# A change to a kernel

A Trainium2 kernel in raw Bass for eight cores. Each change is traced through the code before it is run; then its result is given, and at the end why.

## The reference

~~~python
import math
import jax
import jax.numpy as jnp
from jax import lax
D_MODEL = 1024
BATCH = 4
SEQ = 8192
DEPTH = 1
D_MIX = D_MODEL
D_CONV = D_MIX // 2
CONV_GROUPS = 8
CONV_GROUP_DIM = D_CONV // CONV_GROUPS
CONV_K_MIX = 3
DN_HEADS = 4
DN_HEAD_DIM = (D_MIX - D_CONV) // DN_HEADS
DN_QK = DN_HEADS * DN_HEAD_DIM
DN_V = DN_HEADS * DN_HEAD_DIM
CONV_K_QKV = 4
CHUNK = 64
FFN_HIDDEN = ((8 * D_MODEL // 3 + 255) // 256) * 256
N_MOD = 6
EPS = 1e-6
P_IN = 3 * D_CONV + 2 * DN_QK + 2 * DN_V + 2 * DN_HEADS
def rms_norm(x, gain, eps=EPS):
    x32 = x.astype(jnp.float32)
    y = x32 * lax.rsqrt(jnp.mean(x32 * x32, axis=-1, keepdims=True) + eps)
    return y.astype(x.dtype) * gain
def l2_normalize(x, eps=EPS):
    x32 = x.astype(jnp.float32)
    return (x32 * lax.rsqrt(jnp.sum(x32 * x32, axis=-1, keepdims=True) + eps)).astype(x.dtype)
def adaln(x, gain, shift, scale):
    return rms_norm(x, gain) * (1 + scale[:, None, :]) + shift[:, None, :]
def causal_depthwise_conv(u, w):
    k = w.shape[0]
    s = u.shape[1]
    up = jnp.pad(u, ((0, 0), (k - 1, 0), (0, 0)))
    out = up[:, 0:s] * w[0]
    for j in range(1, k):
        out = out + up[:, j:j + s] * w[j]
    return out
def chunked_gated_delta_rule(q, k, v, g, beta):
    out_dtype = v.dtype
    f32 = jnp.float32
    b, h, t, dk = q.shape
    dv = v.shape[-1]
    n = t // CHUNK
    def blocks(a):
        return a.astype(f32).reshape(b, h, n, CHUNK, *a.shape[3:])
    q = blocks(q) * (dk ** -0.5)
    k = blocks(k)
    v = blocks(v)
    beta = blocks(beta)
    g = jnp.cumsum(blocks(g), axis=-1)
    idx = jnp.arange(CHUNK)
    causal = idx[:, None] >= idx[None, :]
    strict = idx[:, None] > idx[None, :]
    decay = jnp.exp(jnp.where(causal, g[..., :, None] - g[..., None, :], -jnp.inf))
    k_beta = k * beta[..., None]
    lower = jnp.where(strict, jnp.einsum('bhncd,bhnsd->bhncs', k_beta, k) * decay, 0.0)
    tri = lower + jnp.eye(CHUNK, dtype=f32)
    rhs = jnp.concatenate([v * beta[..., None], k_beta * jnp.exp(g)[..., None]], axis=-1)
    sol = lax.linalg.triangular_solve(tri, rhs, left_side=True, lower=True, unit_diagonal=True)
    u = sol[..., :dv]
    w = sol[..., dv:]
    attn = jnp.where(causal, jnp.einsum('bhncd,bhnsd->bhncs', q, k) * decay, 0.0)
    g_last = g[..., -1]
    q_dec = q * jnp.exp(g)[..., None]
    k_dec = k * jnp.exp(g_last[..., None] - g)[..., None]
    def step(state, inp):
        attn_c, u_c, w_c, q_c, k_c, gl_c = inp
        v_new = u_c - jnp.einsum('bhck,bhkv->bhcv', w_c, state)
        o_c = jnp.einsum('bhck,bhkv->bhcv', q_c, state) + jnp.einsum('bhcs,bhsv->bhcv', attn_c, v_new)
        state = state * jnp.exp(gl_c)[..., None, None] + jnp.einsum('bhck,bhcv->bhkv', k_c, v_new)
        return state, o_c
    xs = tuple(jnp.moveaxis(a, 2, 0) for a in (attn, u, w, q_dec, k_dec, g_last))
    s0 = jnp.zeros((b, h, dk, dv), f32)
    _, o = lax.scan(step, s0, xs)
    o = jnp.moveaxis(o, 0, 2).reshape(b, h, t, dv)
    return o.astype(out_dtype)
def setup_inputs(seed: int = 0) -> dict:
    key = jax.random.key(seed)
    ks = jax.random.split(key, 20)
    f32 = jnp.float32
    L, D = DEPTH, D_MODEL
    def normal(k, shape, scale):
        return jax.random.normal(k, shape, f32) * scale
    dt = jnp.exp(jax.random.uniform(ks[12], (L, DN_HEADS), f32) * (math.log(0.1) - math.log(0.001)) + math.log(0.001))
    return {
        'x': normal(ks[0], (BATCH, SEQ, D), 1.0),
        'c': normal(ks[1], (BATCH, D), 1.0),
        'w_ada': normal(ks[2], (L, D, N_MOD * D), 0.5 * D ** -0.5),
        'b_ada': normal(ks[3], (L, N_MOD * D), 0.02),
        'w_ada_final': normal(ks[4], (D, 2 * D), 0.5 * D ** -0.5),
        'b_ada_final': normal(ks[5], (2 * D,), 0.02),
        'g_norm_mix': 1.0 + normal(ks[6], (L, D), 0.1),
        'g_norm_ffn': 1.0 + normal(ks[7], (L, D), 0.1),
        'g_norm_final': 1.0 + normal(ks[8], (D,), 0.1),
        'w_in': normal(ks[9], (L, D, P_IN), D ** -0.5),
        'conv_w_mix': normal(ks[10], (L, CONV_K_MIX, D_CONV), CONV_K_MIX ** -0.5),
        'conv_w_qkv': normal(ks[11], (L, CONV_K_QKV, 2 * DN_QK + DN_V), CONV_K_QKV ** -0.5),
        'a_log': jnp.log(jax.random.uniform(ks[13], (L, DN_HEADS), f32, minval=1.0, maxval=16.0)),
        'dt_bias': dt + jnp.log(-jnp.expm1(-dt)),
        'g_conv_out': 1.0 + normal(ks[14], (L, D_CONV), 0.1),
        'g_dn_out': 1.0 + normal(ks[15], (L, DN_HEAD_DIM), 0.1),
        'w_out': normal(ks[16], (L, D_MIX, D), D_MIX ** -0.5),
        'w_gate_up': normal(ks[17], (L, D, 2 * FFN_HIDDEN), D ** -0.5),
        'w_down': normal(ks[18], (L, FFN_HIDDEN, D), FFN_HIDDEN ** -0.5),
    }
def reference(x, c, w_ada, b_ada, w_ada_final, b_ada_final, g_norm_mix, g_norm_ffn, g_norm_final,
              w_in, conv_w_mix, conv_w_qkv, a_log, dt_bias, g_conv_out, g_dn_out, w_out, w_gate_up, w_down):
    b, s, _ = x.shape
    c_act = jax.nn.silu(c)
    split_at = [D_CONV, 2 * D_CONV, 3 * D_CONV,
                3 * D_CONV + DN_QK, 3 * D_CONV + 2 * DN_QK,
                3 * D_CONV + 2 * DN_QK + DN_V, 3 * D_CONV + 2 * DN_QK + 2 * DN_V,
                3 * D_CONV + 2 * DN_QK + 2 * DN_V + DN_HEADS]
    for layer in range(DEPTH):
        mod = c_act @ w_ada[layer] + b_ada[layer]
        shift_m, scale_m, gate_m, shift_f, scale_f, gate_f = jnp.split(mod, N_MOD, axis=-1)
        h = adaln(x, g_norm_mix[layer], shift_m, scale_m)
        p = h @ w_in[layer]
        gate_b, gate_c, h_conv, q, k, v, z, a, bt = jnp.split(p, split_at, axis=-1)
        ya = gate_b * causal_depthwise_conv(gate_c * h_conv, conv_w_mix[layer])
        ya = rms_norm(ya.reshape(b, s, CONV_GROUPS, CONV_GROUP_DIM),
                      g_conv_out[layer].reshape(CONV_GROUPS, CONV_GROUP_DIM)).reshape(b, s, D_CONV)
        qkv = jax.nn.silu(causal_depthwise_conv(jnp.concatenate([q, k, v], axis=-1), conv_w_qkv[layer]))
        q, k, v = jnp.split(qkv, [DN_QK, 2 * DN_QK], axis=-1)
        def heads(t):
            return t.reshape(b, s, DN_HEADS, DN_HEAD_DIM).transpose(0, 2, 1, 3)
        q = l2_normalize(heads(q))
        k = l2_normalize(heads(k))
        v = heads(v)
        beta = jax.nn.sigmoid(bt.astype(jnp.float32)).transpose(0, 2, 1)
        g_dec = (-jnp.exp(a_log[layer].astype(jnp.float32))
                 * jax.nn.softplus(a.astype(jnp.float32) + dt_bias[layer].astype(jnp.float32))).transpose(0, 2, 1)
        o = chunked_gated_delta_rule(q, k, v, g_dec, beta).transpose(0, 2, 1, 3)
        o = rms_norm(o, g_dn_out[layer]) * jax.nn.silu(z.reshape(b, s, DN_HEADS, DN_HEAD_DIM))
        yb = o.reshape(b, s, DN_V)
        y = jnp.concatenate([ya, yb], axis=-1) @ w_out[layer]
        x = x + gate_m[:, None, :] * y
        h = adaln(x, g_norm_ffn[layer], shift_f, scale_f)
        gt, up = jnp.split(h @ w_gate_up[layer], 2, axis=-1)
        x = x + gate_f[:, None, :] * ((jax.nn.silu(gt) * up) @ w_down[layer])
    shift_o, scale_o = jnp.split(c_act @ w_ada_final + b_ada_final, 2, axis=-1)
    return adaln(x, g_norm_final, shift_o, scale_o)
~~~

## The kernel

This version passes the check below. Parts that the changes do not touch are left out, as marked.

~~~python
import numpy as np
from contextlib import ExitStack
import concourse.bass as bass
import concourse.mybir as mybir
from concourse.bass_utils import run_bass_kernel_spmd
F32 = mybir.dt.float32
BF = mybir.dt.bfloat16
AF = mybir.ActivationFunctionType
ALU = mybir.AluOpType
AX = mybir.AxisListType
P = 128
D = 1024
TB = 512
NT = 4
PIN = 3592
HID = 2816
NHC = 22
# ... lines 18 to 20 left out
class Ev:
    def __init__(self, nc, es, name, known):
        self.sem = es.enter_context(nc.semaphore("s_" + name))
# ... lines 24 to 27 left out
    def tick(self, *key, by=1):
        self.n += by
        self.now[key] = self.n
        return self.sem, by
    def dma(self, *key):
        return self.tick(*key, by=16)
    def at(self, *key):
        return self.sem, (1 if self.known is None else self.known[key])
def bc(ap, n):
    return bass.AP(ap.tensor, ap.offset, [list(x) for x in ap.ap] + [[0, n]])
def bch(a2, n=4):
    return bass.AP(a2.tensor, a2.offset, [list(a2.ap[0]), [0, n], list(a2.ap[1])])
# ... lines 40 to 45 left out
def weave(*lists):
    at = [((i + 0.5) / len(a), n, i) for n, a in enumerate(lists) for i in range(len(a))]
    return [lists[n][i] for _, n, i in sorted(at)]
def emit(nblk_own, nblk_pre, known, counts):
# ... lines 50 to 83 left out
    x_v = [x_pre.rearrange("(n t p) d -> n p t d", t=NT, p=P)[i] for i in range(nblk_pre)]
    x_v += [x_own.rearrange("(n t p) d -> n p t d", t=NT, p=P)[i] for i in range(nblk_own)]
    out_v = out_d.rearrange("(n t p) d -> n p t d", t=NT, p=P)
    with ExitStack() as es:
        evs = []
        def ev(name):
            e = Ev(nc, es, name, known)
            evs.append(e)
            return e
# ... lines 93 to 98 left out
        identb = sb("identb", [P, P], BF)
        nidentb = sb("nidentb", [P, P], BF)
        onesb = sb("onesb", [P, 2], BF)
        cmb = sb("cmb", [P, 9, P], BF)
# ... lines 103 to 126 left out
        xin = sb("xin", [P, 2, D])
# ... lines 128 to 131 left out
        arena = sb("arena", [P, 28992])
# ... lines 133 to 142 left out
        X = carve(4096)
        s1 = X.rearrange("p a b -> p (a b)")
        u0 = aoff[0]
        qkvp = carve(3120, BF, 12)
        ucv = carve(1040, BF, 4)
# ... lines 148 to 153 stand in the diff
        sl = arena[:, u0 + 5632:u0 + 6656].rearrange("p (a b) -> p a b", a=2)
        kT, ktok, v, M = ([carve(1024, BF), s1[:, 1024 * i:1024 * i + 1024].bitcast(BF).rearrange("p (a b) -> p a b", a=4)]
                          for i in range(4))
        qT, W, T, Q, attn = (carve(1024, BF) for _ in range(5))
# ... lines 158 to 160 left out
        S32, Sd = carve(512), carve(512)
        Sbf = carve(256, BF)
# ... lines 163 to 168 stand in the diff
            return tile[:, c, :].rearrange("p (a b) -> p a b", a=4)
        def full(b):
            return b >= nblk_pre
# ... lines 172 to 184 left out
        const_in, cmb_in, sel_in, wab_in, kw_in, vw_in = (
            ev(n) for n in ("const_in", "cmb_in", "sel_in", "wab_in", "kw_in", "vw_in"))
        stA_in, stB_in, brow_in, gfin_in = (ev(n) for n in ("stA_in", "stB_in", "brow_in", "gfin_in"))
# ... lines 188 to 194 stand in the diff
            ev(n) for n in ("setup_dve", "setup_pool", "setup_act", "crep_dve", "fold_pool", "bc_mm", "bc_dve"))
        ssx_act, rx_pool, xs_dve, xT_mm, hT_act, hT_dve = (
            ev(n) for n in ("ssx_act", "rx_pool", "xs_dve", "xT_mm", "hT_act", "hT_dve"))
        pj_mm, pj_act, pj_dve, halo_pool = (ev(n) for n in ("pj_mm", "pj_act", "pj_dve", "halo_pool"))
        ab_mm, ck_mm, ck_act, ksq_dve, ss_mm, cv_mm, v_act, kt_mm, kt_act = (
            ev(n) for n in ("ab_mm", "ck_mm", "ck_act", "ksq_dve", "ss_mm", "cv_mm", "v_act", "kt_mm", "kt_act"))
# ... lines 201 to 208 stand in the diff
            ev(n) for n in ("o_mm", "osq_act", "os_dve", "or_pool", "on_dve", "ot_mm", "ot_act"))
        h_mm, h_act, c_mm, u_dve, uh_pool, cm_mm, cm_act, gb_mm, ya_dve, ysq_act, ys_dve, yr_pool, yn_pool = (
            ev(n) for n in ("h_mm", "h_act", "c_mm", "u_dve", "uh_pool", "cm_mm", "cm_act", "gb_mm", "ya_dve", "ysq_act",
                            "ys_dve", "yr_pool", "yn_pool"))
        z_mm, z_act, op_mm, x1_dve = (ev(n) for n in ("z_mm", "z_act", "op_mm", "x1_dve"))
        fg_mm, fu_mm, fs_act, fa_dve, fd_mm, x2_dve = (
# ... lines 215 to 281 left out
        def prep_steps(b):
            out = [("conv_k", b, 1, h) for h in range(4)]
# ... lines 284 to 296 stand in the diff
                ld = [("x_load", b, 0, tt) for tt in range(NT)]
                n = ld[:2] + [("gap",), n[0], ld[2], n[1], ld[3], ("gap",)] + n[2:]
# ... lines 299 to 306 stand in the diff
                out += [("proj", b, 0, h) for h in range(4)]
            return out + [("halo_out", b)]
        def proj_rest(b):
            out = [("z_gate", b, c) for c in range(NT)] if full(b) else []
            for j in range(4):
                out += [("proj_h", b, j), ("proj_c", b, j)]
            out += [("u_halo", b)]
            if full(b):
                for c in range(NT):
                    out += [("conv_m", b, c), ("gate_b", b, c)]
            return out
# ... lines 318 to 320 left out
        def order():
            yield ("setup",)
            yield from weave([("ada", jid) for jid in range(4)], norm_steps(0, 0)[0])
            yield ("mod_pp", 0)
            yield from norm_steps(0, 0)[1]
# ... lines 326 to 344 stand in the diff
                    continue
                p = b - 1
                ld, op = out_steps(p)
# ... lines 348 to 354 stand in the diff
            ld, op = out_steps(p)
            yield from ld + [("o_T", p, c) for c in range(NT)] + late + op
            n2, n2T = norm_steps(p, 1)
            yield from n2 + n2T + ffn_steps(p) + [("final", p, tt) for tt in range(NT)]
# ... lines 359 to 361 left out
            (0, 32), (32, 64), (64, 96), (96, 128), (128, 144), (160, 192), (192, 224), (224, 240), (256, 304), (304, 352),
            (352, 416)))
# ... lines 364 to 369 stand in the diff
            return ps[bank_of[key]][:].rearrange("p (a b) -> p a b", a=4)
        def psk(key):
            return ps[bank_of[key]]
        def pbk(key):
            return psb[bank_of[key]]
        def pe_program(pe):
# ... lines 376 to 386 left out
            def setup():
                pe.wait_ge(*setup_dve.at("id"))
# ... lines 389 to 441 left out
            def conv_k(b, t, h):
# ... lines 443 to 464 left out
            def sumsq(b):
# ... lines 466 to 477 left out
            def k_tok(b, c):
                take("n", ("kt", b, c), kt_act.at(b, c))
                for h in range(4):
                    pe.wait_ge(*ck_act.at(b, 1, h))
                    mm = pe.transpose(out=pbk(("kt", b, c))[:, h * P:(h + 1) * P], in_=kT[set_of(b)][:, h, c * P:(c + 1) * P],
                                      identity=identb[:])
                mm.then_inc(*kt_mm.tick(b, c))
            def scal1(b):
                t = take("n", ("gc", b), scd.at(b, "gl"))
# ... lines 487 to 493 stand in the diff
                    mm = pe.transpose(out=pbk(("rows", b))[0:48, i * P:(i + 1) * P],
                                      in_=split[:, i, :, :].rearrange("p a b -> p (a b)"), identity=identb[:])
                mm.then_inc(*rows_mm.tick(b))
            def decay(b, c):
# ... lines 498 to 509 left out
            def attn_(b, c):
# ... lines 511 to 521 left out
                for h in range(4):
                    pe.wait_ge(*ck_act.at(b, 0, h))
                    mm = pe.matmul(hs(t, h), lhsT=kT[set_of(b)][:, h, c * P:(c + 1) * P], rhs=qT[:, h, c * P:(c + 1) * P],
                                   start=True, stop=True)
# ... lines 526 to 532 stand in the diff
                mm.then_inc(*t_mm.tick(b, c, 0))
# ... lines 534 to 547 stand in the diff
                    pe.wait_ge(*Q_e)
                    for h in range(4):
                        mm = pe.matmul(hs(t, h), lhsT=c4(Q, c)[:, h, :], rhs=c4(W, c)[:, h, :], start=True, stop=True)
                    mm.then_inc(*t_mm.tick(b, c, lvl))
                t = take("n", ("q", b, c, lvl), Q_act.at(b, c, lvl) if lvl < 6 else Qf_dve.at(b, c))
                if lvl == 6:
                    pe.wait_ge(*W_e)
                    pe.wait_ge(*Q_e)
                for h in range(4):
                    mm = pe.matmul(hs(t, h), lhsT=c4(W, c)[:, h, :], rhs=c4(Q, c)[:, h, :], start=True, stop=True)
                mm.then_inc(*q_mm.tick(b, c, lvl))
# ... lines 559 to 571 left out
            def st_v(b, c):
                t = take("n", ("v", b, c), vn_act.at(b, c) if full(b) else vs_dve.at(b, c))
                pe.wait_ge(*R_dve.at(b, c))
                pe.wait_ge(*Qf_dve.at(b, c))
# ... lines 576 to 633 left out
            def out_proj(b, tt):
                pe.wait_ge(*ot_act.at(b, tt))
                for hf in range(2):
                    if tt == 0:
                        pe.wait_ge(*rin(("o", b, hf)))
# ... lines 639 to 642 left out
                    mm.then_inc(*op_mm.tick(b, tt, hf))
# ... lines 644 to 655 left out
            def ffn_down(b, hf, G):
                n = min(8, NHC - G * 8)
                pe.wait_ge(*fa_dve.at(b, G * 8 + n - 1))
                pe.wait_ge(*rin(("d", b, hf, G)))
                for tt in range(NT):
                    if G == 0:
                        take("d", ("fd", b, hf, tt), x2_dve.at(b, hf, tt))
                    for j in range(n):
                        J = G * 8 + j
                        mm = pe.matmul(psk(("fd", b, hf, tt))[:], lhsT=actT[:, J, tt * P:(tt + 1) * P],
# ... lines 666 to 672 stand in the diff
            for step, *at in steps:
                if step in do:
                    do[step](*at)
        def sync_program(sp):
            issued = [0]
            xin_free = {}
            def weights(key):
                i = slot_of[key]
                while issued[0] < min(i + NSLOT, len(plan)):
                    n = issued[0]
                    (src, nk, wd), cast, _ = plan[n]
                    if cast == "fold":
                        last = 7 if src.tensor is wout_bf.tensor else NFOLD - 1
                        sp.wait_ge(*fold_out[last % 2].at(last))
                        sp.wait_ge(*fold_out[(last - 1) % 2].at(last - 1))
                    else:
                        sp.wait_ge(*cast.at())
                    if n >= NSLOT:
                        sp.wait_ge(*plan[n - NSLOT][2]())
                    else:
                        sp.wait_ge(*before_ring(n))
                    sp.dma_start(out=ring[ring_slot(n)][:, 0:nk, 0:wd], in_=src).then_inc(*ring_in[ring_slot(n)].dma(n))
                    issued[0] += 1
            def setup():
                for out, in_ in ((cst[:], cst_d), (cTs[:], cT_d), (prm[:, c_negA:c_negA + 4], alog_d),
# ... lines 698 to 700 left out
                    sp.dma_start(out=out, in_=in_).then_inc(*const_in.dma())
            def ada(jid):
# ... lines 703 to 706 left out
                if jid >= 2:
                    sp.wait_ge(*bc_mm.at(jid - 2 if jid < 4 else jid - 1))
                sp.dma_start(out=(stB if odd else stA).rearrange("p (a b) -> p a b", a=8),
                             in_=w_d[:, c0:c0 + 512].rearrange("(k p) c -> p k c", p=P)
                             ).then_inc(*(stB_in if odd else stA_in).dma(jid))
                if kind == "gate" and half == 0:
                    sp.dma_start(out=gates[:, i, :], in_=bbc_d[:, i, :]).then_inc(*brow_in.dma("gate", i))
                    sp.wait_ge(*brow_in.at("gate", i))
                if kind == "mod" and half == 0:
                    sp.dma_start(out=modbc[:, i, :], in_=bbc_d[:, 2 + i, :]).then_inc(*brow_in.dma("mod", i))
                    sp.wait_ge(*brow_in.at("mod", i))
                    if i == 1:
                        sp.wait_ge(*bc_mm.at(3))
                        sp.dma_start(out=stB[:, 3072:4096], in_=gfin_d).then_inc(*gfin_in.dma())
# ... lines 721 to 724 left out
            def fold(i):
                if i < NFOLD:
                    sp.wait_ge(*(fold_pool.at(i - 2) if i > 1 else bc_mm.at(3)))
                    sp.dma_start(out=stB[:, (i % 2) * 1024:(i % 2) * 1024 + 1024], in_=fold_rows(i)[0]
                                 ).then_inc(*fold_in[i % 2].dma(i))
                if i:
                    n = i - 1
                    sp.wait_ge(*fold_pool.at(n))
# ... lines 733 to 743 stand in the diff
            def proj_h(b, j):
                if j == 0:
# ... lines 746 to 752 left out
            def out_proj(b, tt):
# ... lines 754 to 760 left out
            def final(b, tt):
                sp.wait_ge(*fin_pool.at(b, tt))
                sp.dma_start(out=out_v[b - nblk_pre][:, tt, :], in_=X[:, tt, :]).then_inc(*x_out[tt].dma(b))
# ... lines 764 to 769 left out
            for tt in range(NT):
                sp.wait_ge(*x_out[tt].at(NB - 1))
        def pool_program(pool):
# ... lines 773 to 805 left out
            def cast(i):
                rows = slice(i % 8 * P, i % 8 * P + P)
                if i < 24:
                    cols = (slice(0, 2048), slice(3072, 3584), slice(2048, 3072))[i // 8]
                    pool.dma_start(out=win_bf[rows, cols], in_=w_in_d[rows, cols]).then_inc(*cast_a.dma())
                else:
                    cols = slice(2048 * (i // 8 - 3), min(2048 * (i // 8 - 2), 2 * HID))
# ... lines 813 to 882 left out
            def gate_b(b, c):
                r = st[:, 3, c * 8:c * 8 + 8]
                pool.wait_ge(*ys_dve.at(b, c))
# ... lines 886 to 890 left out
                if b > nblk_pre:
                    pool.wait_ge(*ot_mm.at(b - 1, c))
# ... lines 893 to 920 stand in the diff
                elif b:
                    pool.wait_ge(*(S_dve.at("masked") if b == nblk_pre else S_dve.at(b - 1, 3)))
# ... lines 923 to 926 left out
            def o_norm(b, c):
# ... lines 928 to 934 left out
                pool.tensor_tensor(out=r, in0=r, in1=st[:, 5, c * 4:c * 4 + 4], op=ALU.add).then_inc(*or_pool.tick(b, c, 1))
                pool.wait_ge(*or_pool.at(b, c, 1))
                root(r, 4, or_pool.tick(b, c))
            def final(b, tt):
# ... lines 939 to 947 left out
                pool.tensor_tensor(out=X[:, tt, :], in0=X[:, tt, :], in1=sh_o, op=ALU.add).then_inc(*fin_pool.tick(b, tt))
# ... lines 949 to 954 left out
        def dve_program(dve):
# ... lines 956 to 959 left out
                dve.tensor_copy(out=onesb[:], in_=onesf[:, 0:2]).then_inc(*setup_dve.tick("id"))
# ... lines 961 to 1033 left out
            def ab(b):
                t = psk(("ab", b))[:, 0:32].rearrange("p (a b) -> p a b", a=4)
                dve.wait_ge(*ab_mm.at(b))
                if b:
                    dve.wait_ge(*scd.at(b - 1, "sp"))
# ... lines 1039 to 1043 left out
            def conv_k(b, t, h):
                src = (kT[set_of(b)] if t else qT)[:, h, :]
                dst = (M[set_of(b)] if t else attn)[:, h, :]
                dve.wait_ge(*ck_act.at(b, t, h))
# ... lines 1048 to 1055 stand in the diff
            def sumsq(b):
                if full(b):
                    dve.wait_ge(*sca.at(b, "lk"))
                    if b > nblk_pre:
                        dve.wait_ge(*or_pool.at(b - 1, 3, 1))
                    dve.tensor_scalar(out=st[:, 5, 0:16], in0=psk(("ss", b))[:, 16:32], scalar1=P * EPS,
                                      scalar2=P * EPS * EPS, op0=ALU.mult, op1=ALU.add).then_inc(*scd.tick(b, "qe"))
            def scal0(b):
# ... lines 1064 to 1066 left out
                dve.scalar_tensor_tensor(out=sc[:, SPL], in0=sc[:, X32], scalar=0.0, in1=sc[:, XL], op0=ALU.max, op1=ALU.add
                                         ).then_inc(*scd.tick(b, "sp"))
                dve.wait_ge(*scd.at(b, "sp"))
                if b:
                    dve.wait_ge(*gc_mm.at(b - 1))
                else:
                    dve.wait_ge(*setup_dve.at("negA"))
                dve.tensor_tensor(out=sc[:, CG].rearrange("p (a b) -> p a b", a=4),
                                  in0=sc[:, 160:176].rearrange("p (a b) -> p a b", a=4),
                                  in1=bch(prm[:, c_negA:c_negA + 4]), op=ALU.mult).then_inc(*scd.tick(b, "g"))
            def scal1(b):
# ... lines 1078 to 1080 left out
                dve.tensor_copy(out=sc[:, GCL], in_=psk(("gc", b))[:, 0:32]).then_inc(*scd.tick(b, "gl"))
            def scal2(b):
                gc, gl, lk = sc[:, 192:208], sc[:, 208:224], sc[:, LK]
                ex, V, R1 = sc[:, EXI], sc[:, CV], sc[:, CR]
                n = 48 if full(b) else 32
                dve.wait_ge(*scd.at(b, "gl"))
                dve.wait_ge(*sca.at(b, "lk"))
                if b:
                    dve.wait_ge(*sca.at(b - 1, "ex"))
                    dve.wait_ge(*scd.at(b - 1, "split"))
                dve.scalar_tensor_tensor(out=ex[:, 0:16], in0=lk, scalar=-0.5, in1=gc, op0=ALU.mult, op1=ALU.add)
                dve.tensor_scalar(out=ex[:, 16:32], in0=sc[:, 176:192], scalar1=-1.0, scalar2=None, op0=ALU.mult)
                dve.tensor_copy(out=ex[:, 48:64], in_=gl).then_inc(*scd.tick(b, "t1"))
                dve.wait_ge(*scd.at(b, "t1"))
                dve.scalar_tensor_tensor(out=V[:, 16:32], in0=gc, scalar=-2.0, in1=ex[:, 0:16], op0=ALU.mult, op1=ALU.add
                                         ).then_inc(*scd.tick(b, "b"))
                dve.tensor_tensor(out=V[:, 0:16], in0=ex[:, 0:16], in1=ex[:, 16:32], op=ALU.add).then_inc(*scd.tick(b, "aM"))
                if full(b):
                    dve.tensor_copy(out=V[:, 32:48], in_=gc)
                dve.wait_ge(*scd.at(b, "b"))
                dve.tensor_tensor(out=ex[:, 32:48], in0=V[:, 16:32], in1=gl, op=ALU.add).then_inc(*scd.tick(b, "V"))
                dve.wait_ge(*scd.at(b, "V"))
                if b:
                    dve.wait_ge(*rows_mm.at(b - 1))
                def part(i):
                    return split[:, 0:n // 16, i, :]
                def as3(a):
                    return a[:, 0:n].rearrange("p (a b) -> p a b", a=n // 16)
                dve.tensor_copy(out=part(0), in_=as3(V)).then_inc(*scd.tick(b, "h1"))
                dve.wait_ge(*scd.at(b, "h1"))
                dve.tensor_tensor(out=as3(R1), in0=as3(V), in1=part(0), op=ALU.subtract).then_inc(*scd.tick(b, "r1"))
                dve.wait_ge(*scd.at(b, "r1"))
                dve.tensor_copy(out=part(1), in_=as3(R1)).then_inc(*scd.tick(b, "h2"))
                dve.wait_ge(*scd.at(b, "h2"))
                dve.tensor_tensor(out=as3(R1), in0=as3(R1), in1=part(1), op=ALU.subtract).then_inc(*scd.tick(b, "r2"))
                dve.wait_ge(*scd.at(b, "r2"))
                dve.tensor_copy(out=part(2), in_=as3(R1)).then_inc(*scd.tick(b, "split"))
                dve.wait_ge(*sca.at(b, "ex"))
# ... lines 1119 to 1124 stand in the diff
                                ).then_inc(*rows_dve.tick(b))
            def decay(b, c):
                i = 0 if full(b) else c % 2
                dve.wait_ge(*g_mm.at(b, c))
                dve.wait_ge(*ef_act.at(b, c, 0))
                dve.tensor_tensor(out=M[set_of(b)][:, c, :], in0=psk(("g", b, c))[:], in1=Ef[:, i, :], op=ALU.mult
                                  ).then_inc(*M_dve.tick(b, c))
            def attn_(b, c):
                dve.wait_ge(*a_mm.at(b, c))
                dve.wait_ge(*ef_act.at(b, c, 1))
                dve.tensor_tensor(out=attn[:, c, :], in0=psk(("a", b, c))[:], in1=Ef[:, 1, :], op=ALU.mult
# ... lines 1136 to 1145 stand in the diff
            def merge_t(b, c, lvl):
                if lvl < 6:
                    dve.wait_ge(*t_mm.at(b, c, lvl))
                    dve.tensor_copy(out=T[:, c, :], in_=psk(("t", b, c, lvl))[:]).then_inc(*T_dve.tick(b, c, lvl))
                else:
                    dve.wait_ge(*q_mm.at(b, c, lvl))
                    dve.wait_ge(*scd.at(b, "neg"))
                    dve.tensor_tensor(out=c4(Q, c), in0=ps3(("q", b, c, lvl)), in1=bc(col4(b, c, NBETA_), P), op=ALU.mult
                                      ).then_inc(*Qf_dve.tick(b, c))
# ... lines 1155 to 1162 left out
            def st_v(b, c):
                dve.wait_ge(*v_mm.at(b, c))
                dve.tensor_tensor(out=c4(vnews, c % 2), in0=ps3(("v", b, c)), in1=bc(col4(b, c, KD_), P), op=ALU.mult
                                  ).then_inc(*vs_dve.tick(b, c))
            def st_s(b, c):
# ... lines 1168 to 1171 left out
                elif b:
                    dve.wait_ge(*(Sb_act.at("masked") if b == nblk_pre else Sb_act.at(b - 1, 3)))
# ... lines 1174 to 1178 left out
            def o_norm(b, c):
# ... lines 1180 to 1182 left out
                dve.tensor_reduce(out=st[:, 4, c * 4:c * 4 + 4], in_=osq, axis=AX.X, op=ALU.add).then_inc(*os_dve.tick(b, c))
# ... lines 1184 to 1199 left out
            def gate_b(b, c):
                dve.wait_ge(*gb_mm.at(b, c))
                dve.wait_ge(*cm_act.at(b, c))
                if c > 1:
                    dve.wait_ge(*yn_pool.at(b, c - 2))
# ... lines 1205 to 1208 left out
                if b > nblk_pre:
                    dve.wait_ge(*yn_pool.at(b - 1, c))
# ... lines 1211 to 1223 stand in the diff
                dve.wait_ge(*fs_act.at(b, J))
                dve.tensor_tensor(out=actT[:, J, :], in0=psk(("fu", b, J))[:], in1=sl[:, J % 2, :], op=ALU.mult
                                  ).then_inc(*fa_dve.tick(b, J))
            def ffn_down(b, hf, G):
                if G < 2:
                    return
                cols = slice(hf * 512, (hf + 1) * 512)
                for tt in range(NT):
                    dve.wait_ge(*fd_mm.at(b, hf, G, tt))
                    dve.wait_ge(*x1_dve.at(b, tt, hf))
                    dve.tensor_tensor(out=X[:, tt, cols], in0=psk(("fd", b, hf, tt))[:], in1=X[:, tt, cols], op=ALU.add
                                      ).then_inc(*x2_dve.tick(b, hf, tt))
            def final(b, tt):
                dve.wait_ge(*fr_pool.at(b, tt))
                if b == nblk_pre and tt == 0:
                    dve.wait_ge(*bc_dve.at("gs"))
# ... lines 1240 to 1246 stand in the diff
            for step, *at in steps:
                if step in do:
                    do[step](*at)
        def act_program(act):
# ... lines 1251 to 1257 left out
                act.wait_ge(*setup_act.at(1))
                act.activation(out=cact[:], in_=cact[:], func=AF.Exp, scale=-1.0).then_inc(*setup_act.tick("silu"))
# ... lines 1260 to 1266 stand in the diff
                if before:
                    act.wait_ge(*xT_mm.at(*before, 3))
# ... lines 1269 to 1295 left out
            def conv_k(b, t, h):
# ... lines 1297 to 1302 left out
            def k_tok(b, c):
# ... lines 1304 to 1306 left out
            def scal0(b):
# ... lines 1308 to 1315 left out
            def sumsq(b):
# ... lines 1317 to 1320 left out
            def scal2(b):
                act.wait_ge(*scd.at(b, "V"))
                if b > 1:
                    act.wait_ge(*scd.at(b - 2, "neg"))
                act.activation(out=scx[set_of(b)][:, 0:64], in_=sc[:, EXI], func=AF.Exp).then_inc(*sca.tick(b, "ex"))
            def decay(b, c):
# ... lines 1327 to 1334 left out
            def attn_(b, c):
# ... lines 1336 to 1345 left out
            def merge_y(b, c, lvl):
                if c % 2:
                    act.wait_ge(*y_mm.at(b, c, lvl))
                    act.activation(out=W[:, c, :], in_=psk(("y", b, c, lvl))[:], func=AF.Copy).then_inc(*W_act.tick(b, c, lvl))
            def merge_t(b, c, lvl):
                if lvl < 6:
                    act.wait_ge(*q_mm.at(b, c, lvl))
                    act.activation(out=Q[:, c, :], in_=psk(("q", b, c, lvl))[:], func=AF.Copy).then_inc(*Q_act.tick(b, c, lvl))
            def st_v(b, c):
                if full(b):
                    act.wait_ge(*vs_dve.at(b, c))
                    act.activation(out=vnew[:, c % 2, :], in_=psk(("v", b, c))[:], func=AF.Copy).then_inc(*vn_act.tick(b, c))
            def st_s(b, c):
                act.wait_ge(*S_dve.at(b, c))
                act.activation(out=Sbf, in_=S32, func=AF.Copy).then_inc(*Sb_act.tick(b, c))
                if b == LP and c == 3:
                    act.wait_ge(*S_dve.at("masked"))
                    act.activation(out=Sbf, in_=S32, func=AF.Copy).then_inc(*Sb_act.tick("masked"))
            def o_norm(b, c):
                act.wait_ge(*o_mm.at(b, c))
                act.wait_ge(*(os_dve.at(b, c - 1) if c else qd_dve.at(b, 3)))
                act.activation(out=flat(osq), in_=psk(("o", b, c))[:], func=AF.Square).then_inc(*osq_act.tick(b, c))
            def proj_h(b, j):
                act.wait_ge(*h_mm.at(b, j))
                if full(b):
                    if j > 1:
                        act.wait_ge(*u_dve.at(b, j - 2))
                    act.activation(out=hcb[:, j % 2, :], in_=psk(("h", b, j))[:], func=AF.Copy).then_inc(*h_act.tick(b, j))
                else:
                    if j == 0:
                        act.wait_ge(*bc_dve.at("red", 11))
                    act.activation(out=Erow[:, j, :], in_=psk(("h", b, j))[:, 0:P], func=AF.Copy).then_inc(*h_act.tick(b, j))
            def conv_m(b, c):
# ... lines 1379 to 1384 stand in the diff
                act.activation(out=cvt[:, c % 2, :], in_=ya[:, c % 2, :], func=AF.Square).then_inc(*ysq_act.tick(b, c))
            def z_gate(b, c):
                act.wait_ge(*z_mm.at(b, c))
                act.activation(out=zs[:, c, :], in_=psk(("z", b, c))[:], func=AF.Silu).then_inc(*z_act.tick(b, c))
# ... lines 1389 to 1392 left out
            def ffn_up(b, J):
                act.wait_ge(*fg_mm.at(b, J))
                if J > 1:
                    act.wait_ge(*fa_dve.at(b, J - 2))
                elif b + 1 < NB:
                    act.wait_ge(*yn_pool.at(b + 1, 3))
                    act.wait_ge(*ys_dve.at(b + 1, 3))
                act.activation(out=sl[:, J % 2, :], in_=psk(("fg", b, J))[:], func=AF.Silu).then_inc(*fs_act.tick(b, J))
# ... lines 1401 to 1491 left out
def kernel(**inputs):
# ... lines 1493 to 1497 left out
    B, S_, _ = inputs['x'].shape
# ... lines 1499 to 1504 left out
~~~

## The check

Each version is built for the chip and then run in the instruction-level simulator with its race detector on. The run must end, and the outputs must be finite and agree with the reference within bounds. A version can fail by a data race, a semaphore race, a deadlock, NaN or inf, wrong values, a read of memory that it has not written, or a refusal by the build. The simulator fills memory that was never written with NaN and refuses most reads of bytes that still belong to an earlier tile.

## Change 1, to the kernel above

~~~diff
--- before.py
+++ after.py
@@ -148,6 +148,7 @@
         hcb = carve(1024, F32, 2)
         cvt = carve(1024, F32, 2)
         ya = carve(1024, F32, 2)
+        xr = arena[:, u0 + 5184:u0 + 7232].rearrange("p (a b) -> p a b", a=2)
         gates = arena[:, u0 + 4160:u0 + 6208].rearrange("p (a b) -> p a b", a=2)
         crep = arena[:, u0 + 6208:u0 + 7232].rearrange("p (a b) -> p a b", a=8)
         actT = arena[:, u0:u0 + 5632].bitcast(BF).rearrange("p (a b) -> p a b", a=NHC)
@@ -163,6 +164,10 @@
         osq = Erow
         tmp = Erow
         assert aoff[0] <= 28992, aoff[0]
+        def xtile(f, tt):
+            return xin[:, tt % 2, :] if f == 0 or tt < 2 else xr[:, tt % 2, :]
+        def xev(f, tt):
+            return xin_in[tt % 2 if f == 0 or tt < 2 else tt]
         def set_of(b):
             return 0 if b >= nblk_pre else (nblk_pre - b) % 2
         def c4(tile, c):
@@ -188,7 +193,7 @@
         fold_in = [ev("fold0_in"), ev("fold1_in")]
         fold_out = [ev("fold0_out"), ev("fold1_out")]
         cast_a, cast_g = ev("cast_a"), ev("cast_g")
-        xin_in = [ev("xin0_in"), ev("xin1_in")]
+        xin_in = [ev("xin%d_in" % i) for i in range(4)]
         x_out = [ev("x%d_out" % i) for i in range(NT)]
         ring_in = [ev("ring%d_in" % i) for i in range(NSLOT)]
         setup_dve, setup_pool, setup_act, crep_dve, fold_pool, bc_mm, bc_dve = (
@@ -201,8 +206,8 @@
         sca, scd, gc_mm, rows_mm, rows_dve = (ev(n) for n in ("sc_act", "sc_dve", "gc_mm", "rows_mm", "rows_dve"))
         em_mm, ef_act, g_mm, M_dve, er_mm, er_act, ea_mm, a_mm, attn_dve, qd_dve = (
             ev(n) for n in ("em_mm", "ef_act", "g_mm", "M_dve", "er_mm", "er_act", "ea_mm", "a_mm", "attn_dve", "qd_dve"))
-        Ml_pool, Q1_pool, y_mm, t_mm, q_mm, W_act, W_dve, T_dve, Q_act, Qf_dve = (
-            ev(n) for n in ("Ml_pool", "Q1_pool", "y_mm", "t_mm", "q_mm", "W_act", "W_dve", "T_dve", "Q_act", "Qf_dve"))
+        Ml_pool, Ml_dve, Q1_dve, y_mm, t_mm, q_mm, W_act, W_dve, T_dve, Q_act, Qf_dve = (
+            ev(n) for n in ("Ml_pool", "Ml_dve", "Q1_dve", "y_mm", "t_mm", "q_mm", "W_act", "W_dve", "T_dve", "Q_act", "Qf_dve"))
         p_mm, R_dve, v_mm, vs_dve, vn_act, ds_mm, Sd_pool, S_dve, Sb_act = (
             ev(n) for n in ("p_mm", "R_dve", "v_mm", "vs_dve", "vn_act", "ds_mm", "Sd_pool", "S_dve", "Sb_act"))
         o_mm, osq_act, os_dve, or_pool, on_dve, ot_mm, ot_act = (
@@ -284,13 +289,14 @@
             out += [("conv_v", b, c) for c in range(NT)]
             if full(b):
                 out += [("conv_k", b, 0, h) for h in range(4)]
-            out += [("k_tok", b, c) for c in range(NT)]
-            out += [("sumsq", b), ("scal0", b), ("scal1", b), ("scal2", b)]
+            k = [("k_tok", b, c) for c in range(NT)]
+            out += [("sumsq", b), ("scal0", b), k[0], k[1], ("scal1", b), k[2], ("scal2", b), k[3]]
+            dec = [("rows", b)]
             for c in range(NT):
-                out += [("decay", b, c)]
+                dec += [("decay", b, c)]
                 if full(b):
-                    out += [("attn", b, c)]
-            return out
+                    dec += [("attn", b, c)]
+            return out, dec
         def norm_steps(b, f):
             n = [("norm", b, f, tt) for tt in range(NT)]
             if f == 0:
@@ -299,8 +305,7 @@
             return n, [("norm_T", b, f, kp) for kp in range(4)]
         def out_steps(p):
             ld = [("x_load", p, 1, tt) for tt in range(NT)]
-            op = [("out_proj", p, tt) for tt in range(NT)]
-            return ld[:2], [op[0], ld[2], op[1], ld[3]] + op[2:]
+            return ld, [("out_proj", p, tt) for tt in range(NT)]
         def proj_kv(b):
             out = [("halo_in", b)] + [("proj", b, 1, h) for h in range(4)] + [("proj", b, 2, h) for h in range(4)] + [("ab", b)]
             if full(b) or b == LP:
@@ -326,19 +331,20 @@
             late = []
             for b in range(NB):
                 nxt_n, nxt_T = norm_steps(b + 1, 0) if b + 1 < NB else ([], [])
+                prep, dec = prep_steps(b)
                 if not full(b):
                     extra = [("ada", j) for j in ada_of[b]] + [("fold", i) for i in fold_of[b]]
                     casts = [("cast", i) for i in cast_of[b]]
                     if NADA - 1 in ada_of[b]:
                         extra.insert(len(ada_of[b]), ("mod_pp", 1))
                     rest = proj_rest(b) if b == LP else []
-                    A = weave(proj_kv(b) + rest + prep_steps(b) + nxt_T, extra + [("gap",)], casts + [("gap",)], nxt_n + [("gap",)] * 2)
+                    A = weave(proj_kv(b) + rest + prep, extra, casts, nxt_n) + nxt_T + dec
                     yield from weave(A, late) if late else A
                     late = chunk_steps(b, 3)
                     continue
                 first = b == nblk_pre
                 if first:
-                    A = proj_kv(b) + weave(proj_rest(b), prep_steps(b))
+                    A = proj_kv(b) + weave(proj_rest(b), prep + dec)
                     yield from weave(A, late)
                     yield from weave(chunk_steps(b, 3), nxt_n + nxt_T)
                     late = []
@@ -348,7 +354,7 @@
                 yield from ld + weave(proj_kv(b), [("o_T", p, c) for c in range(NT)] + late)
                 n2, n2T = norm_steps(p, 1)
                 yield from op + n2
-                yield from weave(proj_rest(b) + n2T, prep_steps(b))
+                yield from weave(proj_rest(b) + n2T, prep + dec)
                 yield from weave(ffn_steps(p), chunk_steps(b, 3), [("gap",)] * 3 + nxt_n + [("gap",)] * 2 + nxt_T)
                 late = [("final", p, tt) for tt in range(NT)]
             p = NB - 1
@@ -364,6 +370,8 @@
         S1_, BETA_, KD_, EGL_, NS1_, NBETA_ = (16 * i for i in range(6))
         def col4(b, c, at):
             return scx[set_of(b)][:, at + 4 * c:at + 4 * c + 4]
+        def masked(b, c, lvl):
+            return (Ml_pool if c % 2 else Ml_dve).at(b, c, lvl)
         def hs(t, h):
             return t[:, h * P:(h + 1) * P]
         def ps3(key):
@@ -487,7 +495,7 @@
                 pe.wait_ge(*scd.at(b, "g"))
                 pe.matmul(t[:, 0:16], lhsT=Uf, rhs=sc[:, CG], start=True, stop=True)
                 pe.matmul(t[:, 16:32], lhsT=onesf, rhs=sc[:, CG], start=True, stop=True).then_inc(*gc_mm.tick(b))
-            def scal2(b):
+            def rows(b):
                 take("n", ("rows", b), rows_dve.at(b))
                 pe.wait_ge(*scd.at(b, "split"))
                 for i in range(3 if full(b) else 2):
@@ -526,7 +534,7 @@
                 mm.then_inc(*a_mm.tick(b, c))
             def merge1(b, c):
                 t = take("n", ("t", b, c, 0), T_dve.at(b, c, 0))
-                pe.wait_ge(*Ml_pool.at(b, c, 0))
+                pe.wait_ge(*masked(b, c, 0))
                 pe.matmul(t[:], lhsT=identb[:], rhs=bch(nidentb[:]), start=True, stop=False)
                 for h in range(4):
                     mm = pe.matmul(hs(t, h), lhsT=c4(W, c)[:, h, :], rhs=identb[:], start=False, stop=h == 3)
@@ -534,14 +542,14 @@
             def merge_y(b, c, lvl):
                 t = take("n", ("y", b, c, lvl), (W_act if c % 2 else W_dve).at(b, c, lvl))
                 pe.matmul(t[:], lhsT=identb[:], rhs=bch(identb[:]), start=True, stop=False)
-                pe.wait_ge(*Ml_pool.at(b, c, lvl))
+                pe.wait_ge(*masked(b, c, lvl))
                 pe.wait_ge(*T_dve.at(b, c, lvl - 1))
                 for h in range(4):
                     mm = pe.matmul(hs(t, h), lhsT=c4(W, c)[:, h, :], rhs=c4(T, c)[:, h, :], start=False, stop=h == 3)
                 mm.then_inc(*y_mm.tick(b, c, lvl))
             def merge_t(b, c, lvl):
                 W_e = (W_act if c % 2 else W_dve).at(b, c, lvl)
-                Q_e = Q_act.at(b, c, lvl - 1) if lvl > 1 else Q1_pool.at(b, c)
+                Q_e = Q_act.at(b, c, lvl - 1) if lvl > 1 else Q1_dve.at(b, c)
                 if lvl < 6:
                     t = take("n", ("t", b, c, lvl), T_dve.at(b, c, lvl))
                     pe.wait_ge(*W_e)
@@ -666,7 +674,7 @@
                                        rhs=rtile(("d", b, hf, G))[:, j, :], start=(J == 0), stop=(J == NHC - 1))
                     mm.then_inc(*fd_mm.tick(b, hf, G, tt))
             do = {"setup": setup, "ada": ada, "norm_T": norm_T, "proj": proj, "ab": ab, "conv_k": conv_k, "conv_v": conv_v,
-                  "sumsq": sumsq, "k_tok": k_tok, "scal1": scal1, "scal2": scal2, "decay": decay, "attn": attn_,
+                  "sumsq": sumsq, "k_tok": k_tok, "scal1": scal1, "rows": rows, "decay": decay, "attn": attn_,
                   "merge1": merge1, "merge_y": merge_y, "merge_t": merge_t, "st_p": st_p, "st_v": st_v, "st_o": st_o,
                   "st_s": st_s, "proj_h": proj_h, "proj_c": proj_c, "conv_m": conv_m, "gate_b": gate_b, "z_gate": z_gate,
                   "o_T": o_T, "out_proj": out_proj, "ffn_up": ffn_up, "ffn_down": ffn_down}
@@ -733,11 +741,16 @@
                     sp.dma_start(out=fold_rows(n)[1], in_=stB[:, 2048 + (n % 2) * 512:2560 + (n % 2) * 512].bitcast(BF)
                                  ).then_inc(*fold_out[n % 2].dma(n))
             def x_load(b, f, tt):
-                s_ = tt % 2
-                if s_ in xin_free:
-                    sp.wait_ge(*xin_free[s_])
-                xin_free[s_] = xs_dve.at(b, 0, tt) if f == 0 else x1_dve.at(b, tt, 1)
-                sp.dma_start(out=xin[:, s_, :], in_=x_v[b][:, tt, :]).then_inc(*xin_in[s_].dma(b, f, tt))
+                if f and tt > 1:
+                    sp.wait_ge(*yn_pool.at(b, 3))
+                    sp.wait_ge(*ys_dve.at(b, 3))
+                    if b > nblk_pre:
+                        sp.wait_ge(*fa_dve.at(b - 1, NHC - 1))
+                else:
+                    if tt % 2 in xin_free:
+                        sp.wait_ge(*xin_free[tt % 2])
+                    xin_free[tt % 2] = xs_dve.at(b, 0, tt) if f == 0 else x1_dve.at(b, tt, 1)
+                sp.dma_start(out=xtile(f, tt), in_=x_v[b][:, tt, :]).then_inc(*xev(f, tt).dma(b, f, tt))
             def proj(b, t, h):
                 if h == 0 and (full(b) or t == 0):
                     weights(("pj", b, t))
@@ -893,28 +906,29 @@
                 pool.tensor_tensor(out=yn[:, c, :].rearrange("p (a b) -> p a b", a=8),
                                    in0=ya[:, c % 2, :].rearrange("p (a b) -> p a b", a=8), in1=bc(r, 64), op=ALU.mult
                                    ).then_inc(*yn_pool.tick(b, c))
-            def merge1(b, c):
-                if b == 0 and c == 0:
+            def mask_free(b, c, lvl):
+                if lvl == 0:
+                    if b:
+                        pool.wait_ge(*q_mm.at(b - 1, c, 6))
+                elif lvl == 1:
+                    pool.wait_ge(*t_mm.at(b, c, 0))
+                    pool.wait_ge(*Q1_dve.at(b, c))
+                else:
+                    pool.wait_ge(*q_mm.at(b, c, lvl - 1))
+            def merge_mask(b, c, lvl):
+                if c % 2 == 0:
+                    return
+                if b == 0 and lvl == 0:
                     pool.wait_ge(*cmb_in.at())
-                    pool.wait_ge(*setup_dve.at("id"))
-                pool.wait_ge(*M_dve.at(b, c))
-                if b:
-                    pool.wait_ge(*q_mm.at(b - 1, c, 6))
-                pool.tensor_tensor(out=c4(W, c), in0=c4(M[set_of(b)], c), in1=bch(cmb[:, 0, :]), op=ALU.mult
-                                   ).then_inc(*Ml_pool.tick(b, c, 0))
-                pool.wait_ge(*Ml_pool.at(b, c, 0))
-                if b:
-                    pool.wait_ge(*v_mm.at(b - 1, c))
-                pool.tensor_tensor(out=c4(Q, c), in0=c4(W, c), in1=bch(identb[:]), op=ALU.subtract
-                                   ).then_inc(*Q1_pool.tick(b, c))
-            def merge_y(b, c, lvl):
-                if lvl > 1:
-                    pool.wait_ge(*q_mm.at(b, c, lvl - 1))
-                else:
-                    pool.wait_ge(*t_mm.at(b, c, 0))
-                    pool.wait_ge(*Q1_pool.at(b, c))
+                if lvl == 0:
+                    pool.wait_ge(*M_dve.at(b, c))
+                mask_free(b, c, lvl)
                 pool.tensor_tensor(out=c4(W, c), in0=c4(M[set_of(b)], c), in1=bch(cmb[:, lvl, :]), op=ALU.mult
                                    ).then_inc(*Ml_pool.tick(b, c, lvl))
+            def merge1(b, c):
+                merge_mask(b, c, 0)
+            def merge_y(b, c, lvl):
+                merge_mask(b, c, lvl)
             def st_p(b, c):
                 if c:
                     pool.wait_ge(*S_dve.at(b, c - 1))
@@ -1048,8 +1062,10 @@
                 if t and h == 0 and b:
                     if full(b) and b > nblk_pre:
                         dve.wait_ge(*Ml_pool.at(b - 1, 3, 6))
+                        dve.wait_ge(*Ml_dve.at(b - 1, 2, 6))
                     elif b > 1:
                         dve.wait_ge(*Ml_pool.at(b - 2, 3, 6))
+                        dve.wait_ge(*Ml_dve.at(b - 2, 2, 6))
                 if t == 0 and h == 0 and b > nblk_pre:
                     dve.wait_ge(*o_mm.at(b - 1, 3))
                 dve.tensor_tensor(out=dst, in0=src, in1=src, op=ALU.mult).then_inc(*ksq_dve.tick(b, t, h))
@@ -1119,6 +1135,8 @@
                 x_ = scx[set_of(b)]
                 dve.tensor_scalar(out=x_[:, 64:96], in0=x_[:, 0:32], scalar1=-1.0, scalar2=None, op0=ALU.mult
                                   ).then_inc(*scd.tick(b, "neg"))
+            def rows(b):
+                n = 48 if full(b) else 32
                 dve.wait_ge(*rows_mm.at(b))
                 dve.tensor_copy(out=rowsT[:, 0:n // 16, :],
                                 in_=pbk(("rows", b))[0:48, 0:n * 8].rearrange("p (a b) -> p a b", a=n // 16)
@@ -1136,10 +1154,35 @@
                                   ).then_inc(*attn_dve.tick(b, c))
                 qc = qT[:, :, c * P:(c + 1) * P]
                 dve.tensor_tensor(out=qc, in0=qc, in1=Erow, op=ALU.mult).then_inc(*qd_dve.tick(b, c))
+            def mask_free(b, c, lvl):
+                if lvl == 0:
+                    if b:
+                        dve.wait_ge(*q_mm.at(b - 1, c, 6))
+                elif lvl == 1:
+                    dve.wait_ge(*t_mm.at(b, c, 0))
+                    dve.wait_ge(*Q1_dve.at(b, c))
+                else:
+                    dve.wait_ge(*q_mm.at(b, c, lvl - 1))
+            def merge_mask(b, c, lvl):
+                if c % 2:
+                    return
+                if b == 0 and lvl == 0:
+                    dve.wait_ge(*cmb_in.at())
+                if lvl == 0:
+                    dve.wait_ge(*M_dve.at(b, c))
+                mask_free(b, c, lvl)
+                dve.tensor_tensor(out=c4(W, c), in0=c4(M[set_of(b)], c), in1=bch(cmb[:, lvl, :]), op=ALU.mult
+                                  ).then_inc(*Ml_dve.tick(b, c, lvl))
             def merge1(b, c):
+                merge_mask(b, c, 0)
+                dve.wait_ge(*masked(b, c, 0))
+                if b:
+                    dve.wait_ge(*v_mm.at(b - 1, c))
+                dve.tensor_tensor(out=c4(Q, c), in0=c4(W, c), in1=bch(identb[:]), op=ALU.subtract).then_inc(*Q1_dve.tick(b, c))
                 dve.wait_ge(*t_mm.at(b, c, 0))
                 dve.tensor_copy(out=T[:, c, :], in_=psk(("t", b, c, 0))[:]).then_inc(*T_dve.tick(b, c, 0))
             def merge_y(b, c, lvl):
+                merge_mask(b, c, lvl)
                 if c % 2 == 0:
                     dve.wait_ge(*y_mm.at(b, c, lvl))
                     dve.tensor_copy(out=W[:, c, :], in_=psk(("y", b, c, lvl))[:]).then_inc(*W_dve.tick(b, c, lvl))
@@ -1211,13 +1254,13 @@
                 dve.tensor_reduce(out=st[:, 3, c * 8:c * 8 + 8], in_=cvt[:, c % 2, :].rearrange("p (a b) -> p a b", a=8), axis=AX.X,
                                   op=ALU.add).then_inc(*ys_dve.tick(b, c))
             def out_proj(b, tt):
-                dve.wait_ge(*xin_in[tt % 2].at(b, 1, tt))
+                dve.wait_ge(*xev(1, tt).at(b, 1, tt))
                 if b > nblk_pre:
                     dve.wait_ge(*x_out[tt].at(b - 1))
                 for hf in range(2):
                     cols = slice(hf * 512, (hf + 1) * 512)
                     dve.wait_ge(*op_mm.at(b, tt, hf))
-                    dve.tensor_tensor(out=X[:, tt, cols], in0=psk(("op", b, tt, hf))[:], in1=xin[:, tt % 2, cols], op=ALU.add
+                    dve.tensor_tensor(out=X[:, tt, cols], in0=psk(("op", b, tt, hf))[:], in1=xtile(1, tt)[:, cols], op=ALU.add
                                       ).then_inc(*x1_dve.tick(b, tt, hf))
             def ffn_up(b, J):
                 dve.wait_ge(*fu_mm.at(b, J))
@@ -1240,7 +1283,7 @@
                 dve.scalar_tensor_tensor(out=X[:, tt, :], in0=X[:, tt, :], scalar=st[:, 2, 4 + tt:5 + tt], in1=gs_o,
                                          op0=ALU.mult, op1=ALU.mult).then_inc(*fin_dve.tick(b, tt))
             do = {"setup": setup, "ada": ada, "mod_pp": mod_pp, "norm": norm, "norm_T": norm_T, "proj": proj, "ab": ab,
-                  "conv_k": conv_k, "sumsq": sumsq, "scal0": scal0, "scal1": scal1, "scal2": scal2, "decay": decay, "attn": attn_,
+                  "conv_k": conv_k, "sumsq": sumsq, "scal0": scal0, "scal1": scal1, "scal2": scal2, "rows": rows, "decay": decay, "attn": attn_,
                   "merge1": merge1, "merge_y": merge_y, "merge_t": merge_t, "st_p": st_p, "st_v": st_v, "st_s": st_s,
                   "st_o": o_norm, "proj_c": proj_c, "gate_b": gate_b, "out_proj": out_proj, "ffn_up": ffn_up,
                   "ffn_down": ffn_down, "final": final}
@@ -1260,7 +1303,7 @@
             def norm(b, f, tt):
                 src = xin[:, tt % 2, :] if f == 0 else X[:, tt, :]
                 if f == 0:
-                    act.wait_ge(*xin_in[tt % 2].at(b, 0, tt))
+                    act.wait_ge(*xev(0, tt).at(b, 0, tt))
                 else:
                     act.wait_ge(*x1_dve.at(b, tt, 1))
                 before = norm_before(b, f)
@@ -1379,6 +1422,8 @@
                 act.wait_ge(*cm_mm.at(b, c))
                 if c > 1:
                     act.wait_ge(*ys_dve.at(b, c - 2))
+                elif b > nblk_pre:
+                    act.wait_ge(*x1_dve.at(b - 1, 3, 1))
                 act.activation(out=cvt[:, c % 2, :], in_=psk(("cm", b, c))[:], func=AF.Copy).then_inc(*cm_act.tick(b, c))
             def gate_b(b, c):
                 act.wait_ge(*ya_dve.at(b, c))
~~~

### Trace

Step 1. Hunks in order.
- `xr`: a view of arena words u0+5184 to u0+7232, two 1024-word slots.
- `xtile`, `xev`: f=1 with tt of 2 or 3 goes to `xr`, on two new semaphores.
- `xin_in` grows to 4. `Q1_pool` becomes `Q1_dve`, and `Ml_dve` is new.
- `prep_steps` interleaves `k_tok` with the scalar steps, splits out `rows`, and returns `dec` apart.
- `out_steps` puts all four loads first. `order()` is adapted, and pre blocks run `nxt_T` before `dec`.
- `masked`: odd c from Pool, even c from DVE. PE waits follow it.
- SP `x_load`: new waits for the `xr` loads.
- Pool and DVE: mask work split by parity. Q1 moves to DVE.
- DVE `conv_k`: a second mask wait. `rows` is split from `scal2`.
- `out_proj` reads `xtile`. ACT `norm` uses `xev`. ACT `conv_m` gets a wait on `x1_dve`.

Step 2. Masks. Do W, Q and M keep their orders? For c=0, lvl 0, DVE waits `M_dve.at(b, c)` and, for b>0, `q_mm.at(b - 1, c, 6)`, PE's last read of W. Q1 then waits `masked(b, c, 0)`, a needed same-engine semaphore, since the Trainium skill (VectorE) says the pipeline flush does not make a same-engine read-after-write safe. It also waits `v_mm.at(b - 1, c)`, the last read of the old Q. At lvl 1 the mask waits `t_mm.at(b, c, 0)` and `Q1_dve.at(b, c)`, both readers of W. At lvl 6 it waits `q_mm.at(b, c, 5)`, which follows `t_mm` on PE.
For c=1 Pool takes the same waits, and DVE's Q1 waits on `Ml_pool` through `masked`. For a full block with `b > nblk_pre`, M is rewritten only after both `Ml_pool.at(b - 1, 3, 6)` and `Ml_dve.at(b - 1, 2, 6)`; the other blocks with `b > 1` wait for those of `b - 2`. Each of c=1 and c=0 comes earlier on its engine. Operands are all SBUF and the op is unchanged, so it is legal on DVE.

Step 3. Can DVE's new waits hang? DVE in `merge1` waits `t_mm(b,c,0)` after issuing the mask and Q1; PE's matmul needs only `masked`. `merge_y` at lvl 2 waits `q_mm(b,c,1)`, which belongs to the earlier step `merge_t` at lvl 1, and which needs `T_dve` and `Q1_dve` from still earlier steps. No cycle appears.

Step 4. `rows`. PE waits `scd.at(b, "split")`, set in `scal2`, which precedes `rows` in every sequence. DVE's `rows` defines its own `n`. The next overwrite of `split` still waits `rows_mm.at(b - 1)`. `k_tok` needs `ck_act` only, issued earlier. The bank assignment in `take` is left out and is not guessed at.

Step 5. Where does `xr` lie? After `u0` come `qkvp` (3120 words), `ucv` (1040), `hcb` (4160 to 5184), `cvt` (5184 to 6208), `ya` (6208 to 7232). So `xr[0]` is `cvt` and `xr[1]` is `ya`. Two more views cover these words: `sl`, 5632 to 6656, and `actT`, `arena[:, u0:u0 + 5632]`. `actT` has 22 rows of 512 bf16, 256 words each: J=20 is 5120 to 5376, J=21 is 5376 to 5632. `xr[0]` therefore covers most of J=20 and all of J=21.

Step 6. Who uses `cvt` and `ya` before the load? For `x_load(b,1,2)` SP waits `yn_pool.at(b, 3)`, the last read of `ya`, and `ys_dve.at(b, 3)`, the last read of `cvt`. Those close that pair. For `sl`, the wait `fa_dve.at(b - 1, NHC - 1)` follows the last DVE read.

Step 7. Who reads `actT` before the load? PE's `ffn_down(b-1, hf, G)` has `lhsT=actT[:, J, tt * P:(tt + 1) * P]`; G=2 takes n = min(8, 22-16) = 6, J = 16 to 21. It begins with `pe.wait_ge(*fa_dve.at(b, G * 8 + n - 1))`, which is the very event that SP waits for. So `fa_dve(b-1, 21)` releases PE's reads and SP's write together. Does anything else in `x_load` name `fd_mm`? No line does.

Step 8. Could `yn_pool(b,3)` or `ys_dve(b,3)` imply the reads are over? Take the last iteration, b = NB-1, p = NB-2. It yields `proj_rest(b)`, with `gate_b(NB-1, c)`, then `weave(ffn_steps(p), ...)`. Those gate events come before `ffn_down(NB-2)` on PE, so they say nothing about it. After the loop come `ld` for p = NB-1 and so `x_load(NB-1, 1, 2)`, with waits `yn_pool(NB-1,3)`, `ys_dve(NB-1,3)`, `fa_dve(NB-2,21)`.

Step 9. Could SP's earlier stream order it? `x_load(NB-1,1,0)` and tt=1 wait on `xin_free`. No next norm exists there, so the holders are `x1_dve(NB-2,0,1)` and `x1_dve(NB-2,1,1)`, from before that FFN. `weights(key)` for the item at index i issues n up to i+NSLOT-1 and waits `plan[n - NSLOT][2]()`, so only on items before i; using the final down tile releases nothing SP has waited for. `final(NB-2)` sits in `late`, after `ld`. SP's remaining steps at 764 to 769 are left out. By the printed lines no chain runs from `fd_mm(NB-2, 1, 2, tt)` to this load.

Step 10. Why does `cvt` being written by ACT not show the same gap? `conv_m` waits `cm_mm`, a PE product issued after `ffn_down`; the Trainium skill (PSUM) says matmuls start and complete in program order. The DMA has no such PE event behind it. A middle block is like the last, since the `xs_dve` waits there come from `nxt_n`, which is woven in before trailing gaps and `nxt_T`, ahead of the FFN's tail.

Step 11. Remaining places. `conv_m` at c=0 waits `x1_dve.at(b - 1, 3, 1)`, so `cvt` is not rewritten under `out_proj`. `ya` is written by DVE after its wait on `cm_act.at(b, c)`, which follows that same `x1_dve` wait and so DVE's own reads in `out_proj`. ACT's `sl` write for p follows `fg_mm`, which needs norm_T(p,1), hence `x1_dve`. The first full block has no earlier FFN, so its load is clean.

Step 12. Weighing. The mask split, `rows` and the reuse of `cvt`, `ya` and `sl` close. One access stays open: the DMA into `xr[0]` against PE's reads of `actT` rows 20 and 21 in the preceding block's `ffn_down` with G=2, released by the same `fa_dve` event. If the DMA wins, values would also be wrong, but the unordered pair is met first. The forecast is a data race in SBUF, from the second full block on.

Verdict before the run: it fails with a data race (chance of passing: 8 in 100).

### Result

The version produced NaN or inf.

~~~text
NonfiniteError: arena has 32 nan elements, 0.1953125%
~~~

## Trying a fix

Steps 7 and 9 found this fault. The message's 16384 elements fit one 128 by 128 `actT` operand; read as bf16, the 8192 low halves of fp32 `x` give about 8192/256 = 32 NaNs. The load needs `fd_mm` for both values of `hf`.

~~~diff
--- before.py
+++ after.py
@@ -747,4 +747,6 @@
                     if b > nblk_pre:
                         sp.wait_ge(*fa_dve.at(b - 1, NHC - 1))
+                        for hf in range(2):
+                            sp.wait_ge(*fd_mm.at(b - 1, hf, (NHC - 1) // 8, NT - 1))
                 else:
                     if tt % 2 in xin_free:
~~~

The two waits name the last `tt` of G = 21 // 8 = 2 for each `hf`, so PE has finished with rows 20 and 21 before either `xr` load. Every `ffn_down` of the preceding block, and SP's weight steps for it, precede `ld` in `order()`, so a deadlock is unlikely. No space is added. The remaining risk is a second fault, hidden until now, in the left-out bank or chunk lines. Chance of passing: 87 in 100.

The patched version passed the check.

The run confirms that the added waits remove the NaN; the patched version was not run on a chip. They cure the fault. "The load needs `fd_mm` for both values of `hf`" is too strong: PE's last G=2 group suffices, but which `hf` comes last stands in left-out lines. The `fa_dve` wait is now implied.

## Why change 1 failed

The rule that decides the case: an event that tells a matmul its operand is ready does not tell a writer that the matmul has read it. Reuse must wait for the matmul's own completion. One late event covers the earlier reads, because matmuls complete in program order (Trainium skill, PSUM).

A chip could be harmed too: no printed wait orders the DMA behind the last of those reads (not run). The passing kernel loaded tt=2 and 3 into `xin`, outside `actT`.

The trace in hindsight. Steps 5 to 9 reach the real cause: the overlap, the shared release and the absence of any `fd_mm` wait. The wrong step is 12: "If the DMA wins, values would also be wrong, but the unordered pair is met first." It assumed, without a check, that the detector speaks before the corrupted operand is examined, and it named only wrong values as the consequence.

Two printed facts pointed to NaN. `actT` is `.bitcast(BF)` while `xr` holds fp32 x, so stray low halves can be bf16 NaN. And the release event comes before the G=2 reads of row 21, so the DMA had room to land before the last of them.

Whether the detector would also report the pair in this version is not run. The offsets and events that steps 5, 7 and 9 give recount correctly, but "Two more views" in step 5 is an undercount: `gates` (u0+4160 to u0+6208) and `crep` (u0+6208 to u0+7232) also lie over words of `xr`. The patched version leaves both as they are, so the cause stands.

To carry over. When a DMA target is laid over a matmul operand, check that its wait names the matmul's completion and not the operand's producer. If the two views differ in dtype, work out whether the stray bits read as NaN before forecasting a race report.
